# A change to a kernel

A Trainium2 kernel in raw Bass. Each change is traced through the code before it is run; then its result is given, and at the end why.

## The inputs

From the reference program:

~~~python
D_MODEL = 2048
BATCH = 1
SEQ = 256
DEPTH = 1
CHUNK = 64
Q_BLOCK = 128
HEAD_DIM = 128
D_MIX = D_MODEL
D_SB = D_MIX // 2
D_CH = D_MIX - D_SB
N_HEADS_SB = D_SB // HEAD_DIM
N_HEADS_CH = D_CH // HEAD_DIM
LEFT_CHUNKS = 8
BAND = LEFT_CHUNKS + 1
REL_CLIP = 256
N_REL = REL_CLIP + CHUNK
D_IN = 4 * D_SB + 4 * D_CH
NORM_EPS = 1e-6
NEG_BIG = -1e30
MLA_NOPE = 128
MLA_ROPE = 64
MLA_V = 128
MLA_HEADS = D_MODEL // MLA_V
MLA_Q_RANK = 768
MLA_KV_RANK = 512
MLA_QK = MLA_NOPE + MLA_ROPE
ROPE_THETA = 10000.0
SWA_HEAD_DIM = 64
SWA_HEADS = D_MODEL // SWA_HEAD_DIM
SWA_KV_HEADS = 4
SWA_GROUP = SWA_HEADS // SWA_KV_HEADS
WINDOW = 128
BLOCK = 128
REL_BUCKETS = 32
REL_MAX_DIST = 128
D_FF = 5632
CONV_WIDTH = 3
EPS = 1e-6
NEG = -1e30
MLA_IN = MLA_Q_RANK + MLA_KV_RANK + MLA_ROPE
SWA_Q = SWA_HEADS * SWA_HEAD_DIM
SWA_KV = SWA_KV_HEADS * SWA_HEAD_DIM
N_BRANCH = 2
IN_COLS = MLA_IN + SWA_Q + 2 * SWA_KV + N_BRANCH * D_MODEL
_drawn_inputs = setup_inputs
def setup_inputs(seed=0):
    out = dict(first_inputs(seed))
    for name, value in second_inputs(seed + 1).items():
        if name != "x":
            out[name + "_2"] = value
    return out
def setup_inputs(seed=0):
    import zlib
    import numpy as np
    out = dict(_drawn_inputs(seed))
    spreads = {}
    factors = {'norm_g': 6.122,
     'q_norm_g': 8.0,
     'k_norm_g': 8.0,
     'rel_bias': 8.0,
     'g_q_lat_2': 50.392,
     'g_kv_lat_2': 23.096,
     'sinks_2': 56.128,
     'conv_b_2': 200.0,
     'c_2': 3.509,
     'w_ada_2': 3.298,
     'b_ada_2': 8.0,
     'g_pre_mix_2': 8.0,
     'g_post_mix_2': 8.0,
     'w_in_2': 4.818,
     'w_uq_2': 5.144,
     'w_ukv_2': 4.839,
     'rel_bias_2': 44.38,
     'w_o_2': 4.82,
     'g_pre_ffn_2': 8.0,
     'g_post_ffn_2': 8.0,
     'w_up_2': 4.689,
     'conv_w_2': 4.679,
     'w_down_2': 4.686}
    for name, (base, spread) in spreads.items():
        noise = np.random.default_rng([zlib.crc32(name.encode()), seed]).standard_normal(out[name].shape)
        drawn = base * np.exp(spread * noise) if base else spread * noise
        out[name] = __import__('jax').numpy.asarray(drawn.astype(out[name].dtype))
    for name, factor in factors.items():
        out[name] = (out[name] * factor).astype(out[name].dtype)
    return out
~~~

## The kernel

This version passes the check below. Parts that the changes do not touch are left out, as marked.

~~~python
from contextlib import ExitStack, contextmanager
import numpy as np
import concourse.bass as bass
from concourse import mybir
F32 = mybir.dt.float32
F32R = mybir.dt.float32r
BF16 = mybir.dt.bfloat16
ALU = mybir.AluOpType
ACT = mybir.ActivationFunctionType
AX = mybir.AxisListType
ds = bass.ds
P = 128
SEQ = 256
ST = SEQ // P
D = 2048
KT = D // P
PANEL = 512
SLOTS = KT // 2
AHEAD = 3
RING = 4
EPS = 1e-6
NEG = -1e30
HD = 128
N_A = N_B = 8
CHUNK = 64
REL_CLIP = 256
N_REL = REL_CLIP + CHUNK
MLA_H, ROPE, Q_RANK, KV_RANK = 16, 64, 768, 512
QT, VT = Q_RANK // P, KV_RANK // P
# ... lines 30 to 37 left out
C_ADA, C_CONVB, C_CONVW = 128, 256, 384
PARAM_ROWS = [108, 96, FT * 2, FT * 2, FT * 2, FT * 2]
SH1, SC1, GT1, SH2, SC2, GT2 = range(6)
class Tally:
# ... lines 42 to 47 left out
        if self.i is not None and key in self.stride:
# ... lines 49 to 52 left out
    def ready(self, sem, k=1):
        return self._next(("ready", sem.name), k) + self.credits.get(sem.name, 0)
    def free(self, sem, k=1):
        return self._next(("free", sem.name), k)
    def skip(self, sem, k=1, what="ready"):
        self._next((what, sem.name), k)
    @contextmanager
    def loop(self, n, **strides):
# ... lines 61 to 64 left out
        before = dict(self.count)
# ... lines 66 to 74 left out
def block_kernel(nc, x, norm_g, w_in, q_norm_g, k_norm_g, rel_bias, w_out, c_2, w_ada_2, b_ada_2,
# ... lines 76 to 79 left out
    with ctx:
        def sb(name, shape, dt=F32):
            return ctx.enter_context(nc.sbuf_tensor(name, shape, dt))
# ... lines 83 to 89 left out
        def sem(name):
            s = ctx.enter_context(nc.semaphore(name))
            semaphores[name] = s
            return s
# ... lines 94 to 97 left out
        aT_hi, aT_lo = aT[:, :, 0, :], aT[:, :, 1, :]
# ... lines 99 to 104 left out
        X = rows(0, D)
# ... lines 106 to 108 left out
        ADA_SC2 = arena[:, 16384:16384 + D]
# ... lines 110 to 119 left out
        MIX = rows(4096, D)
# ... lines 121 to 132 left out
        pT = sb("pT", [P, 2, 384])
        bias = sb("bias", [P, 1024])
# ... lines 135 to 145 left out
        ones = sb("ones", [P, P])
        col = sb("col", [P, 6 * P])
        mod = sb("mod", [P, 6, KT])
        silu_c = sb("silu_c", [P, KT])
        gains = sb("gains", [P, 4, KT])
        zero_c = sb("zero_c", [P, 1])
        stat = sb("stat", [P, 16])
        spare = sb("spare", [P, 1])
        QK_TILES = 2 * N_B
        mean_b = sb("mean_b", [P, ST, QK_TILES])
        inv_b = sb("inv_b", [P, ST, QK_TILES])
        tmp_b = sb("tmp_b", [P, ST, QK_TILES])
        GATES = (rows(18432, PANEL), rows(12288, PANEL))
        squares = sb("squares", [P, 4 * ST])
        smx = sb("smx", [P, 28])
        sink = sb("sink", [P, SWA_H])
        minus_sink = sb("minus_sink", [P, ST, SWA_H])
        PS = ctx.enter_context(nc.psum_tensor("PS", [P, 8, 512], F32))
        B_T, B_S0, B_S1, B_P, B_O = 2, 3, 4, 5, 7
        B_G = 6
        B_UP1 = 4
        B_Z = ((4, 3), (6, 5))
        table = qkT[0:BUCKETS + 1, 0:SWA_H]
        hot = pT[0:BUCKETS + 1, 0, 0:383]
        expanded = pT[0:SWA_H, 1, 0:383]
        conv_g = [s_sb[:, 0, 0:SEQ], pT[:, 0, 0:SEQ]]
        conv_u = [s_sb[:, 1, 0:SEQ], pT[:, 1, 0:SEQ]]
# ... lines 173 to 178 stand in the diff
        hi_ready, lo_ready = sem("hi_ready"), sem("lo_ready")
        chunk_used = sem("chunk_used")
        acc_ready = sem("acc_ready")
        acc_free = [sem("acc_free0"), sem("acc_free1")]
# ... lines 183 to 197 left out
        silu_ready = sem("silu_ready")
        act_step, dve_step, pool_step = sem("act_step"), sem("dve_step"), sem("pool_step")
        var_ready, std_ready = sem("var_ready"), sem("std_ready")
        x2_ready = sem("x2_ready")
# ... lines 202 to 207 stand in the diff
        o_ready, o_done = sem("o_ready"), sem("o_done")
        sums_b_ready, mean_b_ready, inv_b_ready = sem("sums_b_ready"), sem("mean_b_ready"), sem("inv_b_ready")
        sb_staged, sb_transposed, sb_qkT = sem("sb_staged"), sem("sb_transposed"), sem("sb_qkT")
        sb_zdone, sb_ln, sb_spdone, sb_cum = sem("sb_zdone"), sem("sb_ln"), sem("sb_spdone"), sem("sb_cum")
# ... lines 212 to 246 left out
        START_B = (1, 3)
        X_PIECES = ((0, 256), (256, 512), (512, 1024), (1024, 1536), (1536, D))
        COLUMNS = ((0, 1), (2, 3), (4,), (5,), (6,), (7,), (), ())
        def due(slot, after, start, before):
            j, odd = divmod(slot - after, 2)
            who = start if j >= 0 else before
            return None if odd or who is None else (*who, j % 4)
        FINAL_ORDER = ((0, 0), (0, 1), (0, 2), (0, 3), (1, 0), (1, 2), (1, 1), (1, 3))
        BY_PE = ((1, 2), (1, 3))
        N_PANELS = 16 + 4 + 3 + 1 + 4 + 4 + 4 + 4
        UQ, N_UQ, N_UKV = 4 * (HD + ROPE), 4 * QT, 4 * VT
        @block.sync
        def _(sp):
            T = Tally(sp, credits)
            n_raw, n_ada, n_bias = [0], [0], [0]
            def load(src, first=False):
# ... lines 263 to 300 left out
            for j, (a, b) in enumerate(X_PIECES):
                sp.dma_start(X[:, :, a:b], x[0, :, a:b].rearrange("(s p) n -> p s n", p=P)).then_inc(x_landed[j], 16)
                if j < RING:
                    load_chunk(W_IN, j, C_B0, first=True)
            def g1_ada(kt0):
                def beside(i, slot):
                    if slot % 2 == 0:
                        load_ada(i * P + kt0 * P, (SH1, SC1)[slot // 4] * D + 1024 * (slot // 2 % 2))
                return beside
            def chunk_bias(h):
# ... lines 311 to 313 left out
                for q0 in (0, CHUNK):
                    first, end = 2 * P * b + CHUNK - q0, 2 * P * (b + 1)
                    src = bass.AP(rel_bias.tensor, h * N_REL, [[1, CHUNK], [1, end - first]])
                    sp.dma_start(bias[q0:q0 + CHUNK, first:end], src).then_inc(bias_landed[b], 16)
# ... lines 318 to 330 left out
            def ada_piece(part, kt0):
                def beside(i, slot):
                    if slot % 2 == 0:
                        load_ada(i * (2 * P) + (kt0 + slot // 4) * P, part * D + 1024 * (slot // 2 % 2))
                return beside
# ... lines 336 to 387 left out
            for k, (s, b) in enumerate(FINAL_ORDER):
                cols = slice(PANEL * b, PANEL * (b + 1))
# ... lines 390 to 396 left out
        def _(pool):
# ... lines 398 to 441 left out
            pool.wait_ge(rows_T, 8 + 8)
            for s in range(ST):
                nc.gpsimd.dma_start(X[:, s, :], x[0, s * P:(s + 1) * P, :]).then_inc(x_again, 16)
            pool.wait_ge(s_read, credits["s_read"] + N_B)
            nc.gpsimd.memset(bias[:, 0:384], 0.0).then_inc(pool_step, 1)
            pool.wait_ge(pool_step, 15)
            select(bias[:, 0:P], ALU.is_ge, 0, 1, -1, NEG).then_inc(mask_ready, 1)
            select(bias[:, 2 * P:3 * P], ALU.is_ge, 0, 1, -1, NEG).then_inc(mask_ready, 1)
            def rope(dst, src, heads, done):
                def by_half(t):
                    return t[:, :, 0:ROPE * heads].rearrange("p s (e h n) -> p s e h n", e=heads, h=2)
                to, at, c, sn = by_half(tmp_r), by_half(src), by_half(cosT), by_half(sinT)
# ... lines 454 to 457 left out
                nc.gpsimd.tensor_tensor(dst[:, :, 0:w], src, cosT[:, :, 0:w], ALU.mult).then_inc(pool_step, 1)
                pool.wait_ge(pool_step, T.ready(pool_step))
                nc.gpsimd.tensor_tensor(dst[:, :, 0:w], dst[:, :, 0:w], tmp_r[:, :, 0:w], ALU.add).then_inc(done, 1)
# ... lines 461 to 468 left out
            for s in range(ST):
                nc.gpsimd.dma_start(x1_dram[s * P:(s + 1) * P, :], X[:, s, :]).then_inc(x_saved, 16)
# ... lines 471 to 520 left out
            nc.gpsimd.dma_start(G_MIX, bass.AP(g_post_mix_2.tensor, 0, [[0, P], [1, D]])).then_inc(row_landed, 16)
            pool.wait_ge(x_saved, 32)
            pool.wait_ge(gates_used, credits["gates_used"] + 4 + 4 + 4)
            nc.gpsimd.dma_start(B_MIX, bass.AP(b_ada_2.tensor, GT1 * D, [[0, P], [1, D]])).then_inc(row_landed, 16)
            for s in range(ST):
                nc.gpsimd.dma_start(X[:, s, :], x1_dram[s * P:(s + 1) * P, :]).then_inc(x_again, 16)
            pool.wait_ge(rows_T, 8 + 8 + 8 + 5 + 8)
            nc.gpsimd.memset(ADA_GT2, 0.0).then_inc(acc_zeroed, 1)
            pool.wait_ge(acc_zeroed, 6)
            nc.gpsimd.dma_start(ADA_GT2[0:1, :], b_ada_2[:, GT2 * D:(GT2 + 1) * D]).then_inc(ffn_row_landed, 16)
            pool.wait_ge(rows_ready, 8)
            nc.gpsimd.dma_start(G_FFN, bass.AP(g_post_ffn_2.tensor, 0, [[0, P], [1, D]])).then_inc(ffn_row_landed, 16)
        @block.scalar
        def _(act):
            T = Tally(act, credits)
            n = [0]
            def split(width=PANEL):
                m = n[0]
                n[0] += 1
                act.wait_ge(landed[m % RING], T.ready(landed[m % RING], 16))
                act.wait_ge(chunk_used, T.free(chunk_used))
                nc.scalar.activation(part_of(w_hi, m, width), part_of(raw, m, width), ACT.Copy).then_inc(hi_ready, 1)
            for at, src in ((C_NORM, norm_g), (C_C, c_2)):
                act.dma_start(PARAM[at:at + KT, 0, :], src.rearrange("a (r n) -> (a r) n", n=P)).then_inc(norm_landed, 16)
            give(act, "qkT_full", "pT_full", "sb_qkT", "sb_w_done")
            nc.scalar.preload_act_table_set("natural_log_exp_and_others")
            def square(src, total):
                width = src.shape[-1]
                dst = s_sb[:, :, :].rearrange("p a b -> p (a b)")[:, 0:width] if width <= Q_RANK else \
                    PS[:, B_S1:B_S1 + 2, :].rearrange("p b n -> p (b n)")[:, 0:width]
                nc.scalar.activation(dst, src, ACT.Square, accum_out=total).then_inc(act_step, 1)
                act.wait_ge(act_step, T.ready(act_step))
            def root(at, n=ST):
                act.wait_ge(std_ready, T.ready(std_ready))
                r = stat[:, 8 + at:8 + at + n]
# ... lines 556 to 561 stand in the diff
                if gain is None:
                    last = nc.scalar.activation(dst[:, 2 * j:2 * j + 2, :], bank.rearrange("p (k t) -> p k t", k=2),
                                                ACT.Copy)
                else:
                    for k in range(2):
                        last = nc.scalar.activation(dst[:, 2 * j + k, :], bank[:, SEQ * k:SEQ * (k + 1)],
                                                    ACT.Identity, bias=shift(2 * j + k), scale=gain(2 * j + k))
                last.then_inc(aT_hi_ready, 1)
            def first_panel(*columns, out=None, **banks):
                for slot in range(SLOTS):
                    for j in COLUMNS[slot]:
                        columns_hi(j, *columns, **banks)
                    if out is not None and slot == SLOTS - 1:
                        out()
                    split()
# ... lines 577 to 590 left out
            def after_S(kind, i=None, j=None):
# ... lines 592 to 596 left out
                for e in range(n):
                    if kind == "swa":
                        nc.scalar.activation(by_tile(12)[:, :, e], by_tile(4)[:, :, e], ACT.Exp,
                                             bias=sink[:, ds(i * 8 + (2 * j + e), 1)])
                    for t, (a, b) in enumerate(((0, P), (P, 384))):
                        last = nc.scalar.activation(s_sb[:, e, a:b], s_sb[:, e, a:b], ACT.Exp,
                                                    bias=smx[:, 4 + n * t + e:5 + n * t + e],
# ... lines 604 to 618 left out
            def sb_T():
# ... lines 620 to 622 left out
                nc.scalar.activation(qkT[:, SEQ:], PS[:, B_T, SEQ:], ACT.Copy).then_inc(sb_qkT, 1)
            def sb_Z(b):
# ... lines 625 to 629 left out
                for e, w in ((0, SEQ), (1, P)):
                    nc.scalar.activation(s_sb[:, e, 0:w], s_sb[:, e, 0:w], ACT.Exp, scale=-1.0).then_inc(act_step, 1)
# ... lines 632 to 635 left out
            def sb_C(b):
# ... lines 637 to 639 left out
                nc.scalar.activation(pT[:, 1, 0:P], PS[:, B_Z[b][1], 0:P], ACT.Exp).then_inc(sb_w_done, 1)
# ... lines 641 to 647 left out
            def copy_out(dst, chunks=SLOTS, row_scale=None):
                for s in range(ST):
                    products(s, chunks)
                    d = dst(s)
                    nc.scalar.activation(d, PS[:, s, 0:d.shape[-1]], ACT.Copy,
                                         scale=row_scale(s) if row_scale else 1.0).then_inc(acc_free[s], 1)
            def gate(func, gates=GATES[1], row_scale=None):
# ... lines 655 to 657 left out
                for s in range(ST):
                    products(s)
                    nc.scalar.activation(gates[:, s, :], PS[:, s, :], func,
                                         scale=row_scale(s) if row_scale else 1.0).then_inc(acc_free[s], 1)
            SP_ = ACT_PANEL
            norm = (lambda k: col[:, C_NORM + k:C_NORM + k + 1], lambda k: zero_c[:])
            def x_square(s, half):
                for j in range(3 + 2 * half):
                    act.wait_ge(x_landed[j], 16)
                nc.scalar.activation(X_SQ, X[:, s, 1024 * half:1024 * (half + 1)], ACT.Square,
                                     accum_out=squares[:, 2 * s + half:2 * s + half + 1]).then_inc(act_step, 1)
# ... lines 669 to 671 left out
            nc.scalar.activation(silu_c[:], col[:, C_C:C_C + KT], ACT.Exp, scale=-1.0).then_inc(silu_ready, 1)
# ... lines 673 to 702 left out
            nc.scalar.activation(inv_b[:], inv_b[:], ACT.Exp, scale=-0.5).then_inc(inv_b_ready, 1)
# ... lines 704 to 762 left out
                    split()
                x1_squares(i + 1)
            act.nop().then_inc(var_ready, 1)
            T.skip(acc_ready, 4)
# ... lines 767 to 773 stand in the diff
                    copy_out(lambda s: LATR[:, s, PANEL:2 * PANEL])
                split(lat_width(SLOTS + AHEAD + slot))
            for slot in range(SLOTS):
                if slot == SLOTS - 1:
# ... lines 778 to 790 left out
            for e in range(2):
                part = slice(ROPE * e, ROPE * (e + 1))
# ... lines 793 to 795 left out
            for g in range(4):
                for k in range(QT):
# ... lines 798 to 806 left out
                    if g == 0 and k < 4:
                        part, s = divmod(k, ST)
# ... lines 809 to 815 left out
            for g in range(4):
                for k in range(VT):
                    if k == VT - 1:
                        for s in range(ST):
# ... lines 820 to 823 left out
                            nc.scalar.activation(V[:, s, PANEL * g:PANEL * (g + 1)], PS[:, 2 + s, :], ACT.Copy,
                                                 scale=stat[:, 12 + s:13 + s]).then_inc(v_out, 1)
# ... lines 826 to 841 left out
            def mix_squares(p, rows=range(ST)):
                for s in rows:
                    products(s)
                    square(PS[:, 2 * (p % 2) + s, :], squares[:, p + 4 * s:p + 4 * s + 1])
# ... lines 846 to 849 left out
            first_panel(aT_hi, out=first_squares)
            for p in range(1, 3):
                for slot in range(SLOTS - 1):
                    split()
                mix_squares(p)
                split()
            def x2_square(j):
                s, half = j // 2, j % 2
                act.wait_ge(x2_ready, j + 1)
                square(X[:, s, 1024 * half:1024 * (half + 1)], squares[:, 2 * s + half:2 * s + half + 1])
            for slot in range(SLOTS - 2):
                split()
            mix_squares(3, [0])
            act.nop().then_inc(var_ready, 1)
            root(0, 1)
            split()
            x2_square(0)
            mix_squares(3, [1])
            act.nop().then_inc(var_ready, 1)
            root(1, 1)
            x2_square(1)
            x2_square(2)
            x2_square(3)
            act.nop().then_inc(var_ready, 1)
            root(2)
            split()
            act.wait_ge(mod_ready, T.ready(mod_ready, 4))
            def cross(b, bank, parts=(0, 1)):
                if b == 0 and 1 in parts:
                    act.wait_ge(chunk_used, T.ready(chunk_used, SLOTS))
                for k in parts:
                    last = nc.scalar.activation(halves[b][k], PS[:, bank + 2 * k, SEQ:2 * SEQ], ACT.Copy)
                last.then_inc(conv_b, 1)
            def taps(pair, b, summed=None):
                act.wait_ge(conv_sum, summed or T.ready(conv_sum))
                act.wait_ge(y_done, T.free(y_done))
                for k, (dst, tile) in enumerate(((conv_g[b], pair), (conv_u[b], pair + FT))):
                    last = nc.scalar.activation(dst, halves[b][k], ACT.Identity,
                                                bias=col[:, ds(tile + C_CONVB, 1)],
                                                scale=col[:, ds(tile + (C_CONVW + 2 * P), 1)])
# ... lines 890 to 896 left out
            def up_panel(before, odd, last=False):
                for slot in range(SLOTS):
# ... lines 899 to 908 left out
                        act.wait_ge(spread_done, 3)
                        nc.scalar.activation(ADA_GT2, PS[:, 0:4, :].rearrange("p b n -> p (b n)"), ACT.Copy)\
                            .then_inc(g_copied, 1)
# ... lines 912 to 918 stand in the diff
                up_panel(i * 4 + 2, False)
            up_panel(40, True, last=True)
            for b in range(2):
                cross(b, B_UP1 + b, (1,))
# ... lines 923 to 946 left out
            for s in range(ST):
                for b in range(4):
                    act.wait_ge(down_done, 4 * s + b + 1)
                    nc.scalar.activation(JUNK[:, 4 * s + b, :], PS[:, 4 * s + b, :], ACT.Square,
                                         accum_out=squares[:, 4 * s + b:4 * s + b + 1]).then_inc(bank_squared, 1)
# ... lines 952 to 957 left out
        def _(dve):
            T = Tally(dve, credits)
            n = [0]
            def split(width=PANEL):
                m = n[0]
                n[0] += 1
                dve.wait_ge(hi_ready, T.ready(hi_ready))
                nc.vector.tensor_tensor(part_of(w_lo, m, width), part_of(raw, m, width),
                                        part_of(w_hi, m, width).bitcast(F32), ALU.subtract).then_inc(lo_ready, 1)
            def link(ins):
                ins.then_inc(dve_step, 1)
                dve.wait_ge(dve_step, T.ready(dve_step))
# ... lines 970 to 1001 left out
            def ada(acc, half, kt):
# ... lines 1003 to 1005 left out
                part = acc[:, 1024 * half:1024 * (half + 1)]
                dve.wait_ge(ada_done, T.ready(ada_done, 0))
                nc.vector.scalar_tensor_tensor(out=part, in0=ada_raw[:, j, :], scalar=silu_c[:, ds(kt, 1)],
                                               in1=part, op0=ALU.mult, op1=ALU.add).then_inc(ada_done, 1)
                T.skip(ada_done)
            n_ada = [0]
            def mod_columns(part):
                dve.wait_ge(ada_cols, T.ready(ada_cols))
                nc.vector.tensor_tensor(mod[:, part, :], PS[:, B_O, 0:KT], mod[:, part, :], ALU.add)\
                    .then_inc(mod_ready, 1)
                T.skip(mod_ready)
            def mod_sums(part, bank):
                dve.wait_ge(ada_cols, T.ready(ada_cols))
                total = tmp_b[:, 0, :]
                link(nc.vector.tensor_reduce(total, PS[:, bank:bank + 4, :].rearrange("p b (k n) -> p (b k) n", k=4),
                                             AX.X, ALU.add))
                nc.vector.tensor_tensor(mod[:, part, :], total, col[:, C_ADA + KT * part:C_ADA + KT * (part + 1)],
                                        ALU.add).then_inc(mod_ready, 1)
                T.skip(mod_ready)
            def gain(j, g, part):
                dve.wait_ge(mod_ready, T.ready(mod_ready, 0))
                nc.vector.scalar_tensor_tensor(out=gains[:, j, :], in0=mod[:, part, :], scalar=1.0,
                                               in1=col[:, g:g + KT], op0=ALU.add, op1=ALU.mult).then_inc(mod_ready, 1)
                dve.wait_ge(mod_ready, T.ready(mod_ready))
            def mean(at, widths, parts=1):
                dve.wait_ge(var_ready, T.ready(var_ready))
                n = ST * len(widths)
                v = stat[:, at:at + n]
                link(nc.vector.tensor_reduce(v, squares[:, 0:n * parts].rearrange("p (s j) -> p s j", s=n), AX.X,
                                             ALU.add))
                for j, width in enumerate(widths):
                    last = nc.vector.tensor_scalar(v[:, ST * j:ST * (j + 1)], v[:, ST * j:ST * (j + 1)], 1.0 / width,
                                                   EPS, ALU.mult, ALU.add)
                last.then_inc(std_ready, 1)
            def newton(r, v, t):
                link(nc.vector.tensor_tensor(t, r, r, ALU.mult))
                link(nc.vector.scalar_tensor_tensor(out=t, in0=t, scalar=-0.5, in1=v, op0=ALU.mult, op1=ALU.mult))
                link(nc.vector.scalar_tensor_tensor(out=r, in0=t, scalar=1.5, in1=r, op0=ALU.add, op1=ALU.mult))
            def row_mean(s, parts):
                dve.wait_ge(var_ready, T.ready(var_ready))
                v = stat[:, s:s + 1]
                link(nc.vector.tensor_reduce(v, squares[:, parts * s:parts * (s + 1)], AX.X, ALU.add))
                nc.vector.tensor_scalar(v, v, 1.0 / D, EPS, ALU.mult, ALU.add).then_inc(std_ready, 1)
            def inverse_rms(at, n=ST):
                dve.wait_ge(var_ready, T.ready(var_ready))
                newton(stat[:, 8 + at:8 + at + n], stat[:, at:at + n], smx[:, 0:n])
            def diagonals(at, n=ST):
                for j in range(n):
                    last = nc.vector.tensor_scalar(diag[:, j, :], ident[:], stat[:, 8 + at + j:9 + at + j], None,
                                                   ALU.mult)
                last.then_inc(rows_ready, 2)
            def columns_lo(j, dst, hi, gain=None, shift=None, banks=B_T):
                dve.wait_ge(aT_hi_ready, T.ready(aT_hi_ready))
                bank = PS[:, banks + j % 4, :]
                if gain is not None and shift is None:
                    for k in range(2):
                        last = nc.vector.scalar_tensor_tensor(
                            out=dst[:, 2 * j + k, :], in0=bank[:, SEQ * k:SEQ * (k + 1)], scalar=gain(2 * j + k),
                            in1=hi[:, 2 * j + k, :].bitcast(F32), op0=ALU.mult, op1=ALU.subtract)
# ... lines 1065 to 1080 stand in the diff
                               [list(whole.ap[0])] + ([[BAND, heads]] if heads > 1 else []) + [[-1, n]])
            def first_panel(beside, *columns, out=None, **banks):
                for slot in range(SLOTS):
                    for j in COLUMNS[slot]:
                        columns_lo(j, *columns, **banks)
                    if out is not None and slot == SLOTS - 1:
                        out()
                    split()
                    beside(slot)
            def softmax(kind, scale, i=None, j=None):
# ... lines 1091 to 1119 left out
                if kind == "swa":
                    nc.vector.scalar_tensor_tensor(
                        out=smx[:, 4:8].rearrange("p (t e) -> p t e", t=ST), in0=top, scalar=-1.0,
                        in1=minus_sink[:, :, ds(i * 8 + 2 * j, 2)], op0=ALU.mult, op1=ALU.min).then_inc(nm_full, 1)
                else:
                    nc.vector.tensor_scalar(smx[:, 4:6], smx[:, 0:2], -1.0, None, ALU.mult).then_inc(nm_full, 1)
# ... lines 1126 to 1143 left out
            def stage_b(h):
# ... lines 1145 to 1147 left out
                nc.vector.tensor_tensor(stage[:], src, r, ALU.mult).then_inc(stage_full, 1)
# ... lines 1149 to 1157 left out
            def sb_out(h):
                dve.wait_ge(sb_o_ready, T.ready(sb_o_ready))
                nc.vector.tensor_copy(QKV_A[:, :, ds(h * HD, HD)],
                                      PS[:, B_O, 0:2 * HD].rearrange("p (t n) -> p t n", t=ST)).then_inc(sb_o_done, 1)
# ... lines 1162 to 1172 left out
            def ada_piece(acc, p, slot, kt0):
                if slot % 2 == 0:
                    ada(acc, slot // 2 % 2, p * 2 + (kt0 + slot // 4))
# ... lines 1176 to 1219 left out
            nc.vector.tensor_scalar(v, v, 1.0 / HD, EPS, ALU.mult, ALU.add).then_inc(mean_b_ready, 1)
# ... lines 1221 to 1272 left out
            def add_out(c0):
                dve.wait_ge(x_again, 32)
                for s in range(ST):
                    products(s)
                    nc.vector.tensor_tensor(X[:, s, ds(c0, PANEL)], X[:, s, ds(c0, PANEL)], PS[:, s, :],
                                            ALU.add).then_inc(acc_free[s], 1)
# ... lines 1279 to 1285 left out
            mod_sums(SC1, B_T)
            with T.loop(2, **OUTP) as i:
                for slot in range(SLOTS):
                    if slot == SLOTS - 1:
                        add_out((i + 2) * PANEL)
                    split()
                    ada_piece(ADA_SC2, i + 2, slot, 0)
            gain(0, C_PREMIX, SC1)
# ... lines 1294 to 1301 stand in the diff
                    ada_piece(ADA_SC2, p, slot, 8)
            for slot in range(SLOTS):
                split(lat_width(3 * SLOTS + AHEAD + slot))
                if slot % 2 == 0:
                    ada_piece(ADA_SC2, 3, slot, 8)
                if 1 <= slot <= 5:
                    columns_lo(slot - 1, latT_lo, latT_hi, lambda k: col[:, C_QLAT + k:C_QLAT + k + 1])
            T.skip(acc_ready, 4)
# ... lines 1310 to 1334 left out
            for g in range(4):
                for k in range(VT):
                    if k == VT - 1:
                        for a in range(2):
                            dve.wait_ge(k_acc, 2 * g + a + 1)
                            for e in range(2):
                                at = 1024 * g + PANEL * a + SEQ * e
# ... lines 1342 to 1403 left out
            def o_slot(slot):
                ada_piece(ADA_SH2[1], 0, slot, 8)
                if slot in (3, 6):
                    half = slot // 6
                    cols = slice(1024 * half, 1024 * (half + 1))
                    dve.wait_ge(spread_done, half + 1)
                    dve.wait_ge(row_landed, 32)
                    nc.vector.tensor_tensor(B_MIX[:, cols], PS[:, B_G:B_G + 2, :].rearrange("p b n -> p (b n)"),
                                            B_MIX[:, cols], ALU.add).then_inc(g_read, 1)
                    dve.wait_ge(g_read, half + 1)
                    link(nc.vector.tensor_tensor(G_MIX[:, cols], B_MIX[:, cols], G_MIX[:, cols], ALU.mult))
            def o_out(i, rows=range(ST)):
                cols = slice(PANEL * i, PANEL * (i + 1))
                for s in rows:
                    gated(s, squares=True)
                    nc.vector.tensor_tensor(MIX[:, s, cols], PS[:, 2 * (i % 2) + s, :], G_MIX[:, cols],
                                            ALU.mult).then_inc(acc_free[s], 1)
            dve.wait_ge(acc_zeroed, 5)
            first_panel(o_slot, aT_lo, aT_hi, out=lambda: o_out(0))
            for p in range(1, 3):
                for slot in range(SLOTS - 1):
                    split()
                    ada_piece(ADA_SH2[1], p, slot, 8)
                o_out(p)
                split()
            for slot in range(SLOTS - 2):
                split()
                ada_piece(ADA_SH2[1], 3, slot, 8)
            ada_piece(ADA_SH2[1], 3, 6, 8)
            def residual(s):
                inverse_rms(s, 1)
                dve.wait_ge(acc_free[s], 1 + N_PANELS)
                for half in range(2):
                    cols = slice(1024 * half, 1024 * (half + 1))
                    nc.vector.scalar_tensor_tensor(out=X[:, s, cols], in0=MIX[:, s, cols], scalar=stat[:, 8 + s:9 + s],
                                                   in1=X[:, s, cols], op0=ALU.mult, op1=ALU.add).then_inc(x2_ready, 1)
            dve.wait_ge(x_again, 64)
            for s in range(ST):
                row_mean(s, 4)
                o_out(3, [s])
                residual(s)
            split()
            mod_columns(SH2)
            mean(2, [D], 2)
            inverse_rms(2)
            diagonals(2)
            split()
            def sums(b, bank, parts=(0, 1)):
                dve.wait_ge(conv_b, T.ready(conv_b))
                for k in parts:
                    last = nc.vector.tensor_tensor(halves[b][k], PS[:, bank + 2 * k, 0:SEQ], halves[b][k], ALU.add)
                last.then_inc(conv_sum, 1)
            def taps(pair, b):
                dve.wait_ge(conv_a, T.ready(conv_a))
                for tap, shift in ((1, 1), (0, 2)):
# ... lines 1459 to 1466 left out
            def product(pair, b):
                dve.wait_ge(conv_s, T.ready(conv_s))
                nc.vector.tensor_tensor(YT[:, ds(pair, 1), :].rearrange("p a t -> p (a t)"), conv_g[b], conv_u[b],
                                        ALU.mult).then_inc(y_done, 1)
            def y_split(kt, slot):
                dve.wait_ge(y_hi, T.ready(y_hi))
                nc.vector.tensor_tensor(aT_lo[:, slot, :], YT[:, ds(kt, 1), :].rearrange("p a t -> p (a t)"),
                                        aT_hi[:, slot, :].bitcast(F32), ALU.subtract).then_inc(y_ready, 1)
            def up_panel(before, odd, kt=None, last=False):
                for slot in range(SLOTS):
# ... lines 1477 to 1480 left out
                    if last and slot == 7:
                        for b in range(2):
                            sums(b, B_UP1 + b, (0,))
                    if slot in (1, 2):
                        sums(slot - 1, (0 if odd else B_UP1) + slot - 1)
                    if slot in (3, 4):
                        taps(before + (slot - 3), slot - 3)
                    if slot in (5, 6):
# ... lines 1489 to 1496 stand in the diff
                up_panel(i * 4, True, i * 2)
                up_panel(i * 4 + 2, False, i * 2 + 1)
            with T.loop(2, **UP) as i:
# ... lines 1500 to 1502 left out
            for b in range(2):
                sums(b, B_UP1 + b, (1,))
# ... lines 1505 to 1535 left out
            def gained(s, b):
                dve.wait_ge(bank_squared, 4 * s + b + 1)
                nc.vector.tensor_tensor(H_FFN[:, s, PANEL * b:PANEL * (b + 1)], PS[:, 4 * s + b, :],
                                        G_FFN[:, PANEL * b:PANEL * (b + 1)], ALU.mult).then_inc(h_ready, 1)
            def mean_square(s):
# ... lines 1541 to 1543 left out
                nc.vector.tensor_scalar(v, v, 1.0 / D, EPS, ALU.mult, ALU.add).then_inc(std_ready, 1)
            def final(s, b):
                cols = slice(PANEL * b, PANEL * (b + 1))
                nc.vector.scalar_tensor_tensor(out=X[:, s, cols], in0=H_FFN[:, s, cols], scalar=stat[:, 8 + s:9 + s],
                                               in1=X[:, s, cols], op0=ALU.mult, op1=ALU.add).then_inc(fin_ready, 1)
# ... lines 1549 to 1561 left out
            nc.vector.tensor_scalar(diag[:, 1, :], ident[:], stat[:, 9:10], None, ALU.mult).then_inc(fin_diag, 1)
# ... lines 1563 to 1568 left out
        def _(pe):
# ... lines 1570 to 1573 left out
            def three(dst, a_hi, a_lo, w_h, w_l, first, last):
                passes = ((a_hi, w_h), (a_hi, w_l), (a_lo, w_h))
                for j, (l, r) in enumerate(passes):
                    mm = pe.matmul(dst, l, r, start=first and j == 0, stop=last and j == 2)
                return mm
            def chunk(slot, kts, a_hi=None, a_lo=None, width=PANEL, k0=0, bank=0, wait=True):
# ... lines 1580 to 1585 left out
                for s in range(ST):
                    if slot == 0 and wait:
                        pe.wait_ge(acc_free[s], T.free(acc_free[s]))
                    for k in range(2):
                        kt = 2 * slot + k
                        mm = three(PS[:, bank + s, 0:width], a_hi[:, k0 + kt, s * P:(s + 1) * P], a_lo[:, k0 + kt, s * P:(s + 1) * P],
                                   wh[:, k, 0:width], wl[:, k, 0:width], kt == 0, kt == kts - 1)
                    if slot == kts // 2 - 1 and s == 0:
                        mm.then_inc(acc_ready, 1)
                mm.then_inc(chunk_used, 1)
            def row_by_row(slots, bank):
                at = [(n[0] + j) % RING for j in range(len(slots))]
                n[0] += len(slots)
                for s in range(ST):
                    for slot, m in zip(slots, at):
# ... lines 1601 to 1604 left out
                        for k in range(2):
                            kt = 2 * slot + k
                            mm = three(PS[:, bank + s, :], aT_hi[:, kt, s * P:(s + 1) * P], aT_lo[:, kt, s * P:(s + 1) * P],
                                       wh[:, k, :], wl[:, k, :], False, kt == KT - 1)
                        if s == 1:
                            mm.then_inc(chunk_used, 1)
                        elif slot == SLOTS - 1:
                            mm.then_inc(acc_ready, 1)
# ... lines 1613 to 1615 left out
            def transpose_group(j, src, scale=None, banks=B_T):
# ... lines 1617 to 1624 left out
                tr.then_inc(rows_T, 1)
            def first_panel(src, scale=None, banks=B_T, step=None):
                def plain(slot, columns):
                    columns(slot + 1)
                    chunk(slot, KT)
                step = step or plain
                pe.wait_ge(rows_ready, T.ready(rows_ready, 2))
                base = T.ready(aT_ready, 8) - 8
                for j in range(4):
                    transpose_group(j, src, scale, banks)
                for slot in range(SLOTS):
                    step(slot, lambda n: pe.wait_ge(aT_ready, base + n))
                    if slot < 4:
                        transpose_group(slot + 4, src, scale, banks)
            def spread(acc, bank, parts):
                for b, part in enumerate(parts):
                    mm = pe.matmul(PS[:, bank + b, :], ones[:], acc[:, PANEL * part:PANEL * (part + 1)], start=True,
                                   stop=True)
                mm.then_inc(spread_done, 1)
            def ada_transpose(acc, bank):
                for k in range(KT):
                    tr = pe.transpose(PS[:, bank + k // 4, P * (k % 4):P * (k % 4 + 1)], acc[:, P * k:P * (k + 1)],
                                      ident[:])
                tr.then_inc(ada_cols, 1)
            def ada_reduce(acc):
                for k in range(KT):
                    mm = pe.matmul(PS[:, B_O, k:k + 1], acc[:, P * k:P * (k + 1)], ones[:, 0:1], start=True, stop=True)
                mm.then_inc(ada_cols, 1)
            def head_T(kind, j=0):
                pe.wait_ge(stage_full, T.ready(stage_full))
                pe.wait_ge(qkT_full, T.free(qkT_full))
                if kind == "mla":
                    for s in range(ST):
                        tr = pe.transpose(PS[:, B_S1, P * s:P * (s + 1)], stage_r[:, s, :], ident[:])
# ... lines 1659 to 1664 left out
            def mla_S(i, j):
# ... lines 1666 to 1668 left out
                at = SEQ * (4 * i + j)
                for t in range(ST):
# ... lines 1671 to 1673 left out
                    mm = pe.matmul(dst, qrT[:, P * t:P * (t + 1)], krT[j % 2][:, 0:P * (t + 1)], start=False, stop=True)
                mm.then_inc(scores_done, 1)
            def head_S(kind):
                pe.wait_ge(qkT_full, T.ready(qkT_full))
                pe.wait_ge(s_read, T.free(s_read))
                for e in range(2 if kind == "swa" else 1):
                    p0, p1 = (SWA_D * e, SWA_D * (e + 1)) if kind == "swa" else (0, P)
                    for t in range(ST):
                        dst = PS[:, B_S0 + e, P * t:P * t + P * (t + 1)]
                        mm = pe.matmul(dst, qkT[p0:p1, P * t:P * (t + 1)], qkT[p0:p1, SEQ:SEQ + P * (t + 1)],
                                       start=True, stop=True)
                mm.then_inc(scores_done, 1)
# ... lines 1686 to 1692 left out
            def head_O(kind, v, heads=1, w=HD):
                pe.wait_ge(pT_full, T.ready(pT_full))
                pe.wait_ge(o_done, T.free(o_done))
                for e in range(heads):
# ... lines 1697 to 1699 left out
                    mm = pe.matmul(dst, pT[:, e, 2 * P:3 * P], v(1), start=False, stop=True)
                mm.then_inc(o_ready, 1)
# ... lines 1702 to 1724 left out
            def sb_O(h):
# ... lines 1726 to 1730 left out
                pe.matmul(PS[:, B_O, HD:2 * HD], pT[:, 1, 0:P], v(1), start=False, stop=True).then_inc(sb_o_ready, 1)
# ... lines 1732 to 1744 left out
            for slot in range(SLOTS):
                pe.wait_ge(aT_ready, base + slot + 1)
# ... lines 1747 to 1835 left out
            def columns_pair(bank, m, offsets, kt, first, last):
                for e, at in enumerate(offsets):
                    w_h, w_l = w_hi[:, m, at:at + HD], w_lo[:, m, at:at + HD]
                    for j, (l, r) in enumerate(((w_h, latT_hi), (w_h, latT_lo), (w_l, latT_hi))):
                        mm = pe.matmul(PS[:, bank, SEQ * e:SEQ * (e + 1)], l, r[:, kt, :], start=first and e == 0 and j == 0,
                                       stop=last and j == 2, skip_group_check=True)
                return mm
            def rows_of(dst, s, m, cols, kt, first, last):
# ... lines 1844 to 1846 left out
                for j, (l, r) in enumerate(((latT_hi, w_h), (latT_hi, w_l), (latT_lo, w_h))):
                    mm = pe.matmul(dst.rearrange("p (h n) -> p h n", h=4), l[:, kt, own], r, start=first and j == 0,
                                   stop=last and j == 2, skip_group_check=True)
                return mm
            for g in range(4):
                for kt in range(QT):
                    m = n[0] % RING
                    n[0] += 1
                    first, last = kt == 0, kt == QT - 1
                    pe.wait_ge(lo_ready, T.ready(lo_ready))
                    for a in range(2):
                        if first:
                            pe.wait_ge(q_out, 3 * g + a - 2) if g else pe.wait_ge(acc_free[a], T.free(acc_free[a], 0) + 1)
                        mm = columns_pair(a, m, [(HD + ROPE) * (2 * a + e) for e in range(2)], kt, first, last)
# ... lines 1861 to 1864 left out
                    for s in range(ST):
                        mm = rows_of(PS[:, 2, SEQ * s:SEQ * (s + 1)], s, m, (HD + ROPE, HD), kt, first and s == 0, last)
# ... lines 1867 to 1871 left out
                    if (g, kt) == (1, 1):
                        pe.wait_ge(kv_diag, 1)
                        for s in range(ST):
                            mm = pe.matmul(PS[:, 3, P * s:P * (s + 1)], ones[:], diag[:, s, :], start=True, stop=True)
# ... lines 1876 to 2056 left out
~~~

## The check

Each version is built for the chip and then run in the instruction-level simulator with its race detector on. The run must end, and the outputs must be finite and agree with the reference within bounds. A version can fail by a data race, a semaphore race, a deadlock, NaN or inf, wrong values, a read of memory that it has not written, or a refusal by the build. The simulator fills memory that was never written with NaN and refuses most reads of bytes that still belong to an earlier tile.

## Change 1, to the kernel above

~~~diff
--- before.py
+++ after.py
@@ -173,6 +173,7 @@
         halves = [[bias[:, 2 * SEQ * b + SEQ * k:2 * SEQ * b + SEQ * (k + 1)] for k in range(2)] for b in range(2)]
         diag = stage[:, :, :, :].rearrange("p a b n -> p (a b) n")
         full = s_sb[:, :, :].rearrange("p a b -> p (a b)")[:, 0:512]
+        scaled = (full, pT[:, :, :].rearrange("p a b -> p (a b)")[:, 0:512])
         x1_dram = nc.dram_tensor("x1_rows", (SEQ, D), F32, kind="Internal").ap()
         win_dram = nc.dram_tensor("window_bias", (SWA_H, TOEP), F32, kind="Internal").ap()
         landed = [sem(f"landed{i}") for i in range(RING)]
@@ -202,6 +203,7 @@
         rows_ready = sem("rows_ready")
         rows_T = sem("rows_T")
         aT_hi_ready, aT_ready = sem("aT_hi_ready"), sem("aT_ready")
+        scaled_ready = sem("scaled_ready")
         stage_full, qk_transposed, qkT_full = sem("stage_full"), sem("qk_transposed"), sem("qkT_full")
         scores_done, s_read, nm_full = sem("scores_done"), sem("s_read"), sem("nm_full")
         p_done, p_transposed, pT_full = sem("p_done"), sem("p_transposed"), sem("pT_full")
@@ -556,6 +558,22 @@
                 nc.scalar.activation(r, stat[:, at:at + n], ACT.Ln).then_inc(act_step, 1)
                 act.wait_ge(act_step, T.ready(act_step))
                 nc.scalar.activation(r, r, ACT.Exp, scale=-0.5).then_inc(var_ready, 1)
+            def columns_scaled(j, before, gain, shift, banks):
+                act.wait_ge(rows_T, T.ready(rows_T))
+                if j > 1:
+                    act.wait_ge(aT_ready, before + j - 1)
+                bank = PS[:, banks + j % 4, :]
+                for k in range(2):
+                    last = nc.scalar.activation(scaled[j % 2][:, SEQ * k:SEQ * (k + 1)], bank[:, SEQ * k:SEQ * (k + 1)],
+                                                ACT.Identity, bias=shift(2 * j + k), scale=gain(2 * j + k))
+                last.then_inc(scaled_ready, 1)
+            def first_scaled_panel(before, gain, shift, out=None, banks=B_T):
+                for slot in range(SLOTS):
+                    for j in COLUMNS[slot]:
+                        columns_scaled(j, before, gain, shift, banks)
+                    if out is not None and slot == SLOTS - 1:
+                        out()
+                    split()
             def columns_hi(j, dst, gain=None, shift=None, banks=B_T):
                 act.wait_ge(rows_T, T.ready(rows_T))
                 bank = PS[:, banks + j % 4, :]
@@ -767,7 +785,7 @@
             T.skip(chunk_used, 4 * SLOTS)
             root(0)
             act.wait_ge(mod_ready, T.ready(mod_ready, 3))
-            first_panel(aT_hi, lambda k: gains[:, 0, k:k + 1], lambda k: mod[:, SH1, k:k + 1],
+            first_scaled_panel(8 + 8, lambda k: gains[:, 0, k:k + 1], lambda k: mod[:, SH1, k:k + 1],
                         out=lambda: copy_out(lambda s: LATR[:, s, 0:PANEL]))
             for slot in range(SLOTS):
                 if slot == SLOTS - 1:
@@ -912,7 +930,8 @@
                     if last and slot == 7:
                         for b in range(2):
                             cross(b, B_UP1 + b, (0,))
-            first_panel(aT_hi, lambda k: gains[:, 1, k:k + 1], lambda k: mod[:, SH2, k:k + 1], banks=B_UP1)
+            first_scaled_panel(8 + 8 + 8 + 5 + 8, lambda k: gains[:, 1, k:k + 1], lambda k: mod[:, SH2, k:k + 1],
+                               banks=B_UP1)
             with T.loop(10, **{k: 4 * v for k, v in LANDED.items()}, free_chunk_used=16,
                         ready_chunk_used=16, ready_conv_sum=4, free_y_done=4, ready_conv_d=4) as i:
                 up_panel(i * 4, True)
@@ -1065,16 +1084,22 @@
                     last.then_inc(aT_ready, 1)
                     T.skip(aT_ready)
                     return
-                if gain is not None:
-                    dve.wait_ge(aT_ready, T.ready(aT_ready, 0))
-                    for k in range(2):
-                        last = nc.vector.tensor_scalar(full[:, SEQ * k:SEQ * (k + 1)], bank[:, SEQ * k:SEQ * (k + 1)],
-                                                       gain(2 * j + k), shift(2 * j + k), ALU.mult, ALU.add)
-                    link(last)
-                    bank = full
                 nc.vector.tensor_tensor(dst[:, 2 * j:2 * j + 2, :], bank.rearrange("p (k t) -> p k t", k=2),
                                         hi[:, 2 * j:2 * j + 2, :].bitcast(F32), ALU.subtract).then_inc(aT_ready, 1)
                 T.skip(aT_ready)
+            def columns_split(j):
+                dve.wait_ge(scaled_ready, T.ready(scaled_ready))
+                whole = scaled[j % 2].rearrange("p (k t) -> p k t", k=2)
+                link(nc.vector.tensor_copy(aT_hi[:, 2 * j:2 * j + 2, :], whole))
+                nc.vector.tensor_tensor(aT_lo[:, 2 * j:2 * j + 2, :], whole, aT_hi[:, 2 * j:2 * j + 2, :].bitcast(F32),
+                                        ALU.subtract).then_inc(aT_ready, 1)
+                T.skip(aT_ready)
+            def first_split_panel(beside):
+                for slot in range(SLOTS):
+                    for j in COLUMNS[slot]:
+                        columns_split(j)
+                    split()
+                    beside(slot)
             def descending(at, n, heads=1):
                 whole = bias[:, :]
                 return bass.AP(whole.tensor, whole.offset + at + n - 1,
@@ -1294,8 +1319,7 @@
             mean(0, [D], 4)
             inverse_rms(0)
             diagonals(0)
-            first_panel(lambda slot: ada_piece(ADA_SC2, 0, slot, 8), aT_lo, aT_hi, lambda k: gains[:, 0, k:k + 1],
-                        lambda k: mod[:, SH1, k:k + 1])
+            first_split_panel(lambda slot: ada_piece(ADA_SC2, 0, slot, 8))
             for p in (1, 2):
                 for slot in range(SLOTS):
                     split(lat_width(p * SLOTS + AHEAD + slot))
@@ -1489,8 +1513,7 @@
                         product(before + (slot - 5), slot - 5)
                     if slot in (0, 7) and kt is not None:
                         ada(ADA_GT2, slot // 7, kt)
-            first_panel(lambda slot: None, aT_lo, aT_hi, lambda k: gains[:, 1, k:k + 1], lambda k: mod[:, SH2, k:k + 1],
-                        banks=B_UP1)
+            first_split_panel(lambda slot: None)
             dve.wait_ge(ffn_row_landed, 32)
             UP = dict(ready_hi_ready=16, ready_conv_b=4, ready_conv_a=4, ready_dve_step=4, ready_conv_s=4)
             with T.loop(8, **UP, ready_ada_landed0=32, ready_ada_landed1=32, ready_ada_done=4) as i:
~~~

### Trace

1. Hunks in order.
   - `scaled`: a pair of [P, 512] F32 views, `full` (s_sb flattened, 0:512) and pT flattened, 0:512.
   - `scaled_ready`: one new semaphore.
   - ACT: `columns_scaled` reads a PSUM bank, writes `scaled[j % 2]`, waits `rows_T` and `aT_ready`, increments `scaled_ready`. `first_scaled_panel` drives it.
   - ACT call sites: the w_in_2 panel with `before` = 16 (banks 2–5) and the FFN panel with `before` = 37 (banks 4–7).
   - DVE `columns_lo`: the branch with gain and shift goes, with its `aT_ready` wait, two tensor_scalars and one `link`.
   - DVE: `columns_split` writes aT_hi and aT_lo; `first_split_panel` drives it at both call sites.

2. Extent and dtype. pT is `sb("pT", [P, 2, 384])`, 768 contiguous F32 per partition, so 0:512 covers row 0 and row 1 columns 0:128. The slice fits, and `rearrange("p (k t) -> p k t", k=2)` gives [P, 2, 256], the shape of `aT_hi[:, 2*j:2*j+2, :]`. No SBUF is added.

3. Operand legality. The ACT instruction is the former Identity with per-partition bias and scale, now to SBUF F32. The DVE copy goes SBUF to SBUF, and the subtract takes two SBUF inputs on all 128 partitions, both starting at partition 0. The Trainium skill warns only about two inputs starting in different quadrants; these share one. aT_hi was already read through `.bitcast(F32)`, and DVE already writes split parts elsewhere.

4. Is the value right? Before, ACT produced hi from the bank and DVE recomputed the affine in `full` to form lo. Now one value v sits in `scaled`, hi is v copied into aT_hi's dtype, and lo is v minus hi. Gain and shift lambdas are unchanged: `gains[:, 0]` with `mod[:, SH1]`, then `gains[:, 1]` with `mod[:, SH2]`. hi + lo reconstructs v as before.

5. Could the subtract read a stale aT_hi? The skill states that a DVE read-after-write needs a semaphore. `link` does `ins.then_inc(dve_step, 1)` and then `dve.wait_ge(dve_step, ...)`, so the copy is complete. The old branch also called `link` once per column, so dve_step's total stays the same for later waits.

6. Reuse of the two buffers, by hand for `before` = 16. j = 0 and 1: no wait, separate buffers. j = 2 writes buffer 0 after `aT_ready >= 16 + 1`, meaning column 0's subtract is done. j = 3 waits 18, column 1 done. j = 4 waits 19, column 2. j = 7 waits 22, column 5, the previous user of buffer 1. The subtract follows the linked copy, so both reads of `whole` are covered.

7. Are 16 and 37 the true aT_ready counts? Each eight-group panel adds 8. Two panels precede w_in_2: 16. Pool's `pool.wait_ge(rows_T, 8 + 8)` agrees. Then come w_in_2 (8), the latent groups `if 1 <= slot <= 5` (5), and the o panel (8), giving 37, as in Pool's `8 + 8 + 8 + 5 + 8` before the last panel. Each printed column path increments aT_ready once.

8. Does dropping `aT_hi_ready` increments strand a waiter? ACT no longer gives eight increments in each of these panels, and DVE no longer calls `columns_lo` there, so `T.ready(aT_hi_ready)` does not advance either. Producer and consumer stay matched for the latent and o panels. An absolute aT_hi_ready wait in omitted lines cannot be examined.

9. PSUM reuse by PE. `plain` runs `columns(slot + 1)`, waiting base + slot + 1, before `transpose_group(slot + 4, ...)`. At slot 0, aT_ready base + 1 implies column 0's DVE ops, which waited on scaled_ready, which fires on ACT's bank read completing. Bank 2 is therefore free for group 4. DVE no longer touches these banks here, so no second reader remains to order.

10. New cycle? ACT now waits on DVE. Slot 0: ACT does columns 0, 1, then split; DVE does columns 0, 1, split (hi_ready from that ACT split), then beside. Slot 1: ACT column 2 needs 17 and column 3 needs 18, both given in DVE's slot 0 before its split. Slot 2: column 4 needs rows_T for group 4, issued after PE chunk 0, and 19, from DVE's slot 1. DVE there needs only the slot 0 split, its ada piece and scaled_ready for column 2, all behind earlier ACT work. Slot 5: column 7 needs 22, given in DVE slot 3. ACT waits only for DVE work of an earlier slot, so no loop forms.

11. WAR on aT_hi, now written by DVE. The old readers are PE matmuls and DVE's own subtracts in `columns_lo`, whose aT_ready PE waited for before those matmuls. DVE waits scaled_ready, ACT waited rows_T, and PE increments it on transposes issued after those matmuls; the skill says matmuls complete in order. aT_lo already depended on this chain.

12. s_sb and pT before the panels. `square` writes s_sb on ACT and waits `act_step` each time, so its junk is finished. pT's attention readers are PE's, in `sb_O` and `head_O`; rows_T comes from later PE instructions in both cases. After the FFN panel, `taps` writes conv_g[1] in pT after conv_sum, which depends on `cross`, which waits chunk_used from PE, which waited aT_ready. All DVE reads of `scaled` are done by then.

13. `hot` and `expanded` also alias pT. Were the window-bias table built during the w_in_2 panel, ACT would overwrite it. The lines that use these names are left out; nothing printed places that work inside the panel.

14. Other waits. `scaled_ready` has one incrementing engine and one waiting engine, so no other increment can satisfy it. ACT's waits on mod_ready for gains and mod precede both panels already.

15. Weighing. Order, counts, PSUM reuse and values close on printed lines. The riskiest new access is ACT's write of `scaled[1]` in pT; its reuse closes with `act.wait_ge(aT_ready, before + j - 1)` and its start with the rows_T wait. The unseen `hot`/`expanded` timing leaves doubt, which would be a race. The forecast is a pass.

Verdict before the run: it passes the check (chance of passing: 73 in 100).

### Result

The version passed the check. It also gave the right result on a Trainium2 chip.

## Why change 1 passed

A near version failed with a data race:

~~~text
PsumBankConflict: PSUM bank conflict (core 0): DVE READ(PS) and the earlier Activation READ(PS) both use PSUM bank 2, partitions 0-31, and nothing orders them: the earlier instruction is Activation instruction #382 and engine DVE is only synchronized with Activation instructions through #380.
Prior Instruction I-2990 : ACT Activation out=[dt.float32r@aT_set+512:[[8192, 128], [1, 256]]] in=[dt.float32@PS_set+1280:[[4096, 128], [1, 256]], dt.float32@mod_set+1:[[96, 128], [1, 1]], dt.float32@gains_set+1:[[64, 128], [1, 1]], 0] func=ActivationFunctionType.Identity  update:S[aT_hi_ready]++1
[cut]
~~~

From that version to this one (the hunks that bear on the fault; 9 others are left out):

~~~diff
--- before.py
+++ after.py
@@ -175,4 +174,5 @@
         diag = stage[:, :, :, :].rearrange("p a b n -> p (a b) n")
         full = s_sb[:, :, :].rearrange("p a b -> p (a b)")[:, 0:512]
+        scaled = (full, pT[:, :, :].rearrange("p a b -> p (a b)")[:, 0:512])
         x1_dram = nc.dram_tensor("x1_rows", (SEQ, D), F32, kind="Internal").ap()
         win_dram = nc.dram_tensor("window_bias", (SWA_H, TOEP), F32, kind="Internal").ap()
@@ -204,4 +204,5 @@
         rows_T = sem("rows_T")
         aT_hi_ready, aT_ready = sem("aT_hi_ready"), sem("aT_ready")
+        scaled_ready = sem("scaled_ready")
         stage_full, qk_transposed, qkT_full = sem("stage_full"), sem("qk_transposed"), sem("qkT_full")
         scores_done, s_read, nm_full = sem("scores_done"), sem("s_read"), sem("nm_full")
@@ -559,4 +559,20 @@
                 act.wait_ge(act_step, T.ready(act_step))
                 nc.scalar.activation(r, r, ACT.Exp, scale=-0.5).then_inc(var_ready, 1)
+            def columns_scaled(j, before, gain, shift, banks):
+                act.wait_ge(rows_T, T.ready(rows_T))
+                if j > 1:
+                    act.wait_ge(aT_ready, before + j - 1)
+                bank = PS[:, banks + j % 4, :]
+                for k in range(2):
+                    last = nc.scalar.activation(scaled[j % 2][:, SEQ * k:SEQ * (k + 1)], bank[:, SEQ * k:SEQ * (k + 1)],
+                                                ACT.Identity, bias=shift(2 * j + k), scale=gain(2 * j + k))
+                last.then_inc(scaled_ready, 1)
+            def first_scaled_panel(before, gain, shift, out=None, banks=B_T):
+                for slot in range(SLOTS):
+                    for j in COLUMNS[slot]:
+                        columns_scaled(j, before, gain, shift, banks)
+                    if out is not None and slot == SLOTS - 1:
+                        out()
+                    split()
             def columns_hi(j, dst, gain=None, shift=None, banks=B_T):
                 act.wait_ge(rows_T, T.ready(rows_T))
@@ -770,5 +786,5 @@
             root(0)
             act.wait_ge(mod_ready, T.ready(mod_ready, 3))
-            first_panel(aT_hi, lambda k: gains[:, 0, k:k + 1], lambda k: mod[:, SH1, k:k + 1],
+            first_scaled_panel(8 + 8, lambda k: gains[:, 0, k:k + 1], lambda k: mod[:, SH1, k:k + 1],
                         out=lambda: copy_out(lambda s: LATR[:, s, 0:PANEL]))
             for slot in range(SLOTS):
@@ -914,5 +931,6 @@
                         for b in range(2):
                             cross(b, B_UP1 + b, (0,))
-            first_panel(aT_hi, lambda k: gains[:, 1, k:k + 1], lambda k: mod[:, SH2, k:k + 1], banks=B_UP1)
+            first_scaled_panel(8 + 8 + 8 + 5 + 8, lambda k: gains[:, 1, k:k + 1], lambda k: mod[:, SH2, k:k + 1],
+                               banks=B_UP1)
             with T.loop(10, **{k: 4 * v for k, v in LANDED.items()}, free_chunk_used=16,
                         ready_chunk_used=16, ready_conv_sum=4, free_y_done=4, ready_conv_d=4) as i:
@@ -1058,7 +1075,6 @@
                 last.then_inc(rows_ready, 2)
             def columns_lo(j, dst, hi, gain=None, shift=None, banks=B_T):
+                dve.wait_ge(aT_hi_ready, T.ready(aT_hi_ready))
                 bank = PS[:, banks + j % 4, :]
-                if shift is None:
-                    dve.wait_ge(aT_hi_ready, T.ready(aT_hi_ready))
                 if gain is not None and shift is None:
                     for k in range(2):
@@ -1069,16 +1085,20 @@
                     T.skip(aT_ready)
                     return
-                if gain is not None:
-                    dve.wait_ge(rows_T, T.ready(rows_T))
-                    dve.wait_ge(aT_ready, T.ready(aT_ready, 0))
-                    for k in range(2):
-                        last = nc.vector.tensor_scalar(full[:, SEQ * k:SEQ * (k + 1)], bank[:, SEQ * k:SEQ * (k + 1)],
-                                                       gain(2 * j + k), shift(2 * j + k), ALU.mult, ALU.add)
-                    link(last)
-                    dve.wait_ge(aT_hi_ready, T.ready(aT_hi_ready))
-                    bank = full
                 nc.vector.tensor_tensor(dst[:, 2 * j:2 * j + 2, :], bank.rearrange("p (k t) -> p k t", k=2),
                                         hi[:, 2 * j:2 * j + 2, :].bitcast(F32), ALU.subtract).then_inc(aT_ready, 1)
                 T.skip(aT_ready)
+            def columns_split(j):
+                dve.wait_ge(scaled_ready, T.ready(scaled_ready))
+                whole = scaled[j % 2].rearrange("p (k t) -> p k t", k=2)
+                link(nc.vector.tensor_copy(aT_hi[:, 2 * j:2 * j + 2, :], whole))
+                nc.vector.tensor_tensor(aT_lo[:, 2 * j:2 * j + 2, :], whole, aT_hi[:, 2 * j:2 * j + 2, :].bitcast(F32),
+                                        ALU.subtract).then_inc(aT_ready, 1)
+                T.skip(aT_ready)
+            def first_split_panel(beside):
+                for slot in range(SLOTS):
+                    for j in COLUMNS[slot]:
+                        columns_split(j)
+                    split()
+                    beside(slot)
             def descending(at, n, heads=1):
                 whole = bias[:, :]
@@ -1300,7 +1320,5 @@
             inverse_rms(0)
             diagonals(0)
-            T.skip(rows_T, 8 + 8)
-            first_panel(lambda slot: ada_piece(ADA_SC2, 0, slot, 8), aT_lo, aT_hi, lambda k: gains[:, 0, k:k + 1],
-                        lambda k: mod[:, SH1, k:k + 1])
+            first_split_panel(lambda slot: ada_piece(ADA_SC2, 0, slot, 8))
             for p in (1, 2):
                 for slot in range(SLOTS):
@@ -1496,7 +1514,5 @@
                     if slot in (0, 7) and kt is not None:
                         ada(ADA_GT2, slot // 7, kt)
-            T.skip(rows_T, 5 + 8)
-            first_panel(lambda slot: None, aT_lo, aT_hi, lambda k: gains[:, 1, k:k + 1], lambda k: mod[:, SH2, k:k + 1],
-                        banks=B_UP1)
+            first_split_panel(lambda slot: None)
             dve.wait_ge(ffn_row_landed, 32)
             UP = dict(ready_hi_ready=16, ready_conv_b=4, ready_conv_a=4, ready_dve_step=4, ready_conv_s=4)
~~~

The easiest place to break is the PSUM bank holding each transposed column group. The Trainium skill's PSUM page says two different engines must not touch one bank and quadrant at once, reads against reads included; the near version's message enforces that.

There, ACT's Identity read the bank into aT_hi, while `columns_lo` with a shift waited only `rows_T` and the `aT_ready` count that DVE itself gives before `nc.vector.tensor_scalar` read the same bank, and took `aT_hi_ready` after that read. The message names ACT #382 reading `PS_set+1280` with `gains_set+1` and `mod_set+1`: bank 2, k = 1 of group 0 in the SH1 panel. DVE was synchronized only through #380. The DVE instruction is not named; it is likely that tensor_scalar.

In this version only ACT reads these banks in the two panels changed. DVE waits `dve.wait_ge(scaled_ready, T.ready(scaled_ready))` and reads `scaled[j % 2]` in SBUF. ACT's reuse of each buffer is held by `act.wait_ge(aT_ready, before + j - 1)`, with bases 16 and 37; PE's reuse of a bank is held by `aT_ready`, whose increment follows scaled_ready.

The kernel before the change also let both engines read the bank. There `dve.wait_ge(aT_hi_ready, T.ready(aT_hi_ready))` at the head of `columns_lo` protected it.

The trace in hindsight. The forecast was right. Step 9 decided it: with DVE off these banks, "no second reader remains to order", which is the pair the near version's message reports. Step 6 closed the replacement risk with waits of 17 for j = 2, 19 for j = 4 and 22 for j = 7, which recount correctly.



Step 13 left the `hot` and `expanded` aliases of pT open because their uses are not printed; the check's pass settles that no race was found there. Step 8's remark about omitted absolute `aT_hi_ready` waits was likewise open, and the run ended. The chip run gave the right result; the near version on a chip is not run.

To carry over. When a change moves which engine reads a PSUM bank, check that any two engines reading that bank are ordered, reads included. If an SBUF double buffer replaces the second read, count the wait that guards each buffer's reuse.
